# A change to a kernel

A Trainium2 kernel in Tile for eight cores. Each change is traced through the code before it is run; then its result is given, and at the end why.

## The inputs

From the reference program:

~~~python
D_MODEL = 1024
BATCH = 1
SEQ = 512
DEPTH = 1
CHUNK = 64
Q_BLOCK = 128
FOX_HEADS = D_MODEL // 128
FOX_HD = 64
FOX_W = FOX_HEADS * FOX_HD
ML_HEADS = 4
ML_HD = D_MODEL // 8
ML_W = ML_HEADS * ML_HD
CONV_K = 4
N_MEM = 256
X_HEADS = 4
X_HD = D_MODEL // X_HEADS
D_FF = 4 * D_MODEL
N_BRANCH = 2
EPS = 1e-6
SPLIT_SIZES = (FOX_W, FOX_W, FOX_W, FOX_HEADS,
               2 * ML_W, ML_W, ML_W, ML_HEADS, ML_HEADS,
               N_BRANCH * D_MODEL)
IN_WIDTH = sum(SPLIT_SIZES)
SPLIT_POINTS = tuple(int(s) for s in np.cumsum(SPLIT_SIZES)[:-1])
kernel_name = "hybrid_fox_mlstm_gated_trunk"
_drawn_inputs = setup_float32
def setup_float32(seed: int = 0) -> dict:
    key = jax.random.key(0)
    ks = jax.random.split(key, 32)
    f32 = jnp.float32
    def nrm(k, shape, fan_in):
        return jax.random.normal(k, shape, f32) * (fan_in ** -0.5)
    def gain(k, shape):
        return 1.0 + 0.02 * jax.random.normal(k, shape, f32)
    return {
        "x": jax.random.normal(ks[0], (BATCH, SEQ, D_MODEL), f32),
        "mem": jax.random.normal(ks[1], (BATCH, N_MEM, D_MODEL), f32),
        "norm_mix": gain(ks[2], (DEPTH, D_MODEL)),
        "norm_xattn": gain(ks[3], (DEPTH, D_MODEL)),
        "norm_mem": gain(ks[4], (DEPTH, D_MODEL)),
        "norm_mlp": gain(ks[5], (DEPTH, D_MODEL)),
        "w_in": nrm(ks[6], (DEPTH, D_MODEL, IN_WIDTH), D_MODEL),
        "b_fox_f": jax.random.uniform(ks[7], (DEPTH, FOX_HEADS), f32, 2.0, 5.0),
        "b_mlstm_i": 0.1 * jax.random.normal(ks[8], (DEPTH, ML_HEADS), f32),
        "b_mlstm_f": jax.random.uniform(ks[9], (DEPTH, ML_HEADS), f32, 3.0, 6.0),
        "b_gate": 0.01 * jax.random.normal(ks[10], (DEPTH, N_BRANCH * D_MODEL), f32),
        "conv_w": nrm(ks[11], (DEPTH, CONV_K, 2 * ML_W), CONV_K),
        "conv_b": 0.01 * jax.random.normal(ks[12], (DEPTH, 2 * ML_W), f32),
        "mlstm_norm": gain(ks[13], (DEPTH, ML_W)),
        "w_up_fox": nrm(ks[14], (DEPTH, FOX_W, D_MODEL), FOX_W),
        "w_up_mlstm": nrm(ks[15], (DEPTH, ML_W, D_MODEL), ML_W),
        "w_mix_out": nrm(ks[16], (DEPTH, D_MODEL, D_MODEL), D_MODEL),
        "w_xq": nrm(ks[17], (DEPTH, D_MODEL, D_MODEL), D_MODEL),
        "w_xkv": nrm(ks[18], (DEPTH, D_MODEL, 2 * D_MODEL), D_MODEL),
        "w_xo": nrm(ks[19], (DEPTH, D_MODEL, D_MODEL), D_MODEL),
        "w_mlp_in": nrm(ks[20], (DEPTH, D_MODEL, D_FF), D_MODEL),
        "w_mlp_out": nrm(ks[21], (DEPTH, D_FF, D_MODEL), D_FF),
        "norm_final": gain(ks[22], (D_MODEL,)),
    }
def setup_float32(seed=0):
    import zlib
    import numpy as np
    out = dict(_drawn_inputs(seed))
    spreads = {}
    factors = {'norm_mix': 4.647,
     'norm_xattn': 8.0,
     'norm_mem': 8.0,
     'norm_mlp': 9.179,
     'b_mlstm_i': 64.0,
     'b_gate': 8.0,
     'conv_b': 24.327,
     'mlstm_norm': 8.0,
     'norm_final': 22.46}
    for name, (base, spread) in spreads.items():
        noise = np.random.default_rng([zlib.crc32(name.encode()), seed]).standard_normal(out[name].shape)
        drawn = base * np.exp(spread * noise) if base else spread * noise
        out[name] = __import__('jax').numpy.asarray(drawn.astype(out[name].dtype))
    for name, factor in factors.items():
        out[name] = (out[name] * factor).astype(out[name].dtype)
    return out
def setup_inputs():
    return {k: jnp.asarray(v).astype(jnp.bfloat16) for k, v in setup_float32(0).items()}
~~~

## The kernel

This version passes the check below. Parts that the changes do not touch are left out, as marked.

~~~python
from concourse import mybir
import concourse.bass as bass
from concourse.replica_groups import get_cc_xor_peer_info
BF = mybir.dt.bfloat16
F16 = mybir.dt.float16
F32 = mybir.dt.float32
AF = mybir.ActivationFunctionType
ALU = mybir.AluOpType
AX = mybir.AxisListType
G8 = [list(range(8))]
ALL = ("core_a", "core_b", "hbm")
def input_shard_spec():
    return {
        "b_fox_f": (None, ALL),
        "b_mlstm_i": (None, ("core_a", "core_b")),
        "b_mlstm_f": (None, ("core_a", "core_b")),
        "b_gate": (None, ALL),
        "mlstm_norm": (None, ALL),
        "w_mlp_in": (None, None, ("core_b", "hbm")),
        "w_mlp_out": (None, ("core_b", "hbm"), None),
        "w_xq": (None, "hbm", ("core_a", "core_b")),
        "w_xo": (None, ("core_a", "core_b"), "hbm"),
    }
def kernel(tc, ins, outs):
# ... lines 25 to 30 left out
    with ExitStack() as es:
        cst = es.enter_context(tc.tile_pool(name="cst", bufs=1))
        big = es.enter_context(tc.tile_pool(name="big", bufs=1))
        wk = es.enter_context(tc.tile_pool(name="wk", bufs=2))
        ps = es.enter_context(tc.tile_pool(name="ps", bufs=1, space=bass.MemoryType.PSUM))
        def pt_(shape, dt, name, tag, bufs):
            return ps.tile(list(shape), dt, name=name, tag=tag, bufs=bufs)
        def pj(shape=(128, 512), dt=F32, name="pj"):
            return pt_(shape, dt, name, "pj", 2)
        def at(shape=(128, 512), dt=F32, name="at"):
            return pt_(shape, dt, name, "at", 2)
        def tp(shape, dt, name="tp"):
            return pt_(shape, dt, name, "tp", 2)
        def sm(shape, dt=F32, name="sm"):
            return pt_(shape, dt, name, "sm", 1)
        def nm(shape=(128, 512), dt=F32, name="nm"):
            return pt_(shape, dt, name, "nm", 1)
        nc.scalar.preload_act_table_set("natural_log_exp_and_others")
        def POW(ap, n):
            nc.gpsimd.tensor_tensor(out=ap, in0=ap, in1=nhalf[:, 0:n], op=ALU.pow)
        xt = [big.tile([128, 1024], BF, name=f"x{j}") for j in range(4)]
        pra = cst.tile([8, 128], BF, name="pra")
        for j in range(4):
            nc.sync.dma_start(out=xt[j][:], in_=x[j * 128:(j + 1) * 128, :])
            if j == 0:
                nc.sync.dma_start(out=pra[:], in_=ins["norm_mix"][0].rearrange("(k p) -> k p", p=128))
        pid = nc.sync.partition_id()
        head = pid // 2
        wqk = big.tile([128, 8, 128], BF, name="wqk")
        wm = big.tile([128, 8, 128], BF, name="wm")
        NV = 3 + 64 + 128 + 64
        wv = big.tile([128, 8, NV], BF, name="wv", tag="wv")
        wg = big.tile([128, 8, 256], BF, name="wg", tag="wg")
        def win(dst, off, n):
            nc.sync.dma_start(out=dst, in_=w_in[:, :, bass.ds(off, n)])
        win(wv[:, :, 0:1], 1536 + pid, 1)
        win(wv[:, :, 1:2], 3596 + head, 1)
        win(wv[:, :, 2:3], 3592 + head, 1)
        win(wv[:, :, 3:67], 1024 + pid * 64, 64)
        win(wv[:, :, 67:195], 2568 + head * 128, 128)
        win(wv[:, :, 195:259], 3080 + pid * 64, 64)
        prb = cst.tile([48, 128], BF, name="prb")
        for i, n in enumerate(["norm_xattn", "norm_mem", "norm_mlp"]):
            nc.sync.dma_start(out=prb[i * 8:(i + 1) * 8, :], in_=ins[n][0].rearrange("(k p) -> k p", p=128))
        nc.sync.dma_start(out=prb[24:32, :], in_=ins["norm_final"][:].rearrange("(k p) -> k p", p=128))
        nc.sync.dma_start(out=prb[32:34, :], in_=ins["b_gate"][0].rearrange("(k p) -> k p", p=128))
        mt = [big.tile([128, 1024], BF, name=f"m{j}") for j in range(2)]
        for j in range(2):
            nc.sync.dma_start(out=mt[j][:], in_=mem[j * 128:(j + 1) * 128, :])
        win(wm[:], 1544 + (pid % 2) * 512 + head * 128, 128)
        win(wqk[:, :, 0:64], pid * 64, 64)
        win(wqk[:, :, 64:128], 512 + pid * 64, 64)
        def const(shape, dt, val, name, eng=None):
            t = cst.tile(shape, dt, name=name)
            (eng or nc.gpsimd).memset(t[:], val)
            return t
        def ident(dt, name):
            t = const([128, 128], dt, 0.0, name)
            nc.gpsimd.affine_select(out=t[:], in_=t[:], compare_op=ALU.not_equal, fill=1.0, base=0, pattern=[[-1, 128]], channel_multiplier=1)
            return t
        id16 = ident(F16, "id16")
        idb = ident(BF, "idb")
        prc = cst.tile([4, 128], BF, name="prc")
# ... lines 94 to 98 left out
        def zero_bank(t):
            nc.tensor.matmul(t[:], lhsT=zrow[:, 0:128], rhs=zrow[:], start=True, stop=False, skip_group_check=True)
# ... lines 101 to 108 left out
        gb = cst.tile([128, 3], BF, name="gb")
# ... lines 110 to 114 left out
        cb = cst.tile([1, 128], BF, name="cb")
# ... lines 116 to 119 left out
        nc.gpsimd.affine_select(out=pmask[:], in_=pmask[:], compare_op=ALU.is_ge, fill=1e4, base=0, pattern=[[1, 128]], channel_multiplier=-1)
        idf = ident(F32, "idf")
        zero_f = const([128, 1], F32, 0.0, "zero_f")
        gn = cst.tile([128, 64], BF, name="gn")
        gnh = cst.tile([128, 64], F32, name="gnh")
        nc.gpsimd.dma_start(out=gn[:], in_=ins["mlstm_norm"][:, :].to_broadcast([128, 64]))
        qT = big.tile([128, 512], F16, name="qT")
        kT = big.tile([128, 512], F16, name="kT")
# ... lines 128 to 130 left out
        vml = big.tile([128, 4, 129], F16, name="vml")
        nc.gpsimd.memset(vml[:, :, 128:129], 1.0)
        wxkv = big.tile([128, 2, 8, 256], BF, name="wxkv")
        wxk, wxv = wxkv[:, 0], wxkv[:, 1]
        wxq = big.tile([128, 4, 256], BF, name="wxq")
        wxo = big.tile([128, 2, 512], BF, name="wxo")
        xkv = ins["w_xkv"][0].rearrange("(k p) n -> p k n", p=128)
        nc.sync.dma_start(out=wxk, in_=xkv[:, :, bass.ds(head * 256, 256)])
        nc.sync.dma_start(out=wxq[:], in_=ins["w_xq"][0].rearrange("(k p) n -> p k n", p=128))
        win(wg[:], 3600 + pid * 256, 256)
        nc.sync.dma_start(out=wxv, in_=xkv[:, :, bass.ds(1024 + head * 256, 256)])
        nc.sync.dma_start(out=wxo[:], in_=ins["w_xo"][0].rearrange("(k p) n -> p k n", p=128))
        xo_n = big.tile([64, 1024], BF, name="xo_n")
        nc.sync.dma_start(out=xo_n[:], in_=x[bass.ds(pid * 64, 64), :])
        wup = big.tile([128, 8, 1024], BF, name="wup")
        wmix = big.tile([128, 8, 1024], BF, name="wmix")
        w1v = ins["w_mlp_in"][0].rearrange("(k p) n -> p k n", p=128)
        w2v = ins["w_mlp_out"][0].rearrange("(k p) n -> p k n", p=128)
        w1 = [big.tile([128, 8, 256], BF, name=f"w1c{c}") for c in range(4)]
        def load_w1(c):
            nc.sync.dma_start(out=w1[c][:], in_=w1v[:, :, c * 256:(c + 1) * 256])
        par = cst.tile([128, 16], F32, name="par")
        g_mix = par[:, 0:8]
        apid = nc.scalar.partition_id()
        aown = (apid % 2) * 64
        awarm = cst.tile([1, 64], BF, name="awarm")
        dg = cst.tile([128, 4, 128], F16, name="dg")
        xT = big.tile([128, 8, 512], F16, name="xT")
        ssq = cst.tile([128, 4], F32, name="ssq")
        vfx = big.tile([128, 4, 64], F16, name="vfx")
        zn = big.tile([128, 2, 4], F32, name="zn")
        src = big.tile([128, 2, 4], F32, name="src")
        ig = big.tile([128, 2, 4], F32, name="ig")
        nc.vector.memset(ig[:, 0, :], 0.0)
        mo = big.tile([128, 4, 64], F32, name="mo")
        mog = big.tile([128, 4, 64], F32, name="mog")
        ab = big.tile([128, 2, 4], F32, name="ab")
        pab = cst.tile([128, 48], F32, name="pab")
        hbg = cst.tile([128, 2], F32, name="hbg")
        order = ExitStack()
        order.enter_context(tc.manual_schedule(engines={mybir.EngineType.Pool, mybir.EngineType.SP}))
        headsec = ExitStack()
        headsec.enter_context(tc.manual_schedule(engines={mybir.EngineType.PE, mybir.EngineType.Activation, mybir.EngineType.DVE}))
        rr = [wk.tile([128, 1], F32, name="rr", tag="rrx", bufs=4) for _ in range(4)]
        xr = [None] * 4
        xps = [None] * 4
        def sq_(j):
            if j != 1:
                jk = wk.tile([128, 1024], BF, name="jk", tag="jka", bufs=1)
                nc.scalar.activation(out=jk[:], in_=xt[j][:], func=AF.Square, accum_out=ssq[:, j:j + 1])
            else:
                jk = wk.tile([128, 1024], BF, name="jk", tag="jkv", bufs=1)
                nc.vector.scalar_tensor_tensor(out=jk[:], in0=xt[j][:], scalar=1.0, in1=xt[j][:], op0=ALU.mult, op1=ALU.mult, accum_out=ssq[:, j:j + 1])
        def rr_(j):
            nc.scalar.activation(out=rr[j][:], in_=ssq[:, j:j + 1], func=AF.Ln, scale=1.0 / 1024, bias=eps[:])
            nc.scalar.activation(out=rr[j][:], in_=rr[j][:], func=AF.Exp, scale=-0.5)
        def xr_(j):
            xr[j] = wk.tile([128, 1024], F16, name="xr", tag="xr")
            nc.vector.tensor_scalar(out=xr[j][:], in0=xt[j][:], scalar1=rr[j][:], scalar2=None, op0=ALU.mult)
        def xp_(j):
            xps[j] = tp([128, 8, 128], F16, "xtp") if j % 2 == 0 else at([128, 8, 128], F16, "xtp")
            for k in range(8):
                nc.tensor.transpose(xps[j][:, k, :], xr[j][:, k * 128:(k + 1) * 128], id16[:])
        def xT_(j):
            nc.vector.tensor_tensor(out=xT[:, 0:5, j * 128:(j + 1) * 128], in0=xps[j][:, 0:5, :], in1=g_mix[:, 0:5].unsqueeze(2).to_broadcast([128, 5, 128]), op=ALU.mult)
            for k in range(5, 8):
                nc.scalar.activation(out=xT[:, k, j * 128:(j + 1) * 128], in_=xps[j][:, k, :], func=AF.Copy, scale=g_mix[:, k:k + 1])
        nc.scalar.copy(out=awarm[:], in_=onesr[:, bass.ds(aown + 67, 64)])
        nc.scalar.copy(out=awarm[:], in_=onesr[:, bass.ds(131 - aown, 64)])
# ... lines 200 to 202 left out
        sq_(2)
        prt = pj([128, 8], BF, "prt")
        nc.tensor.transpose(prt[:], pra[:], idb[0:8, 0:8])
        xr_(0)
# ... lines 207 to 219 left out
        xp_(3)
        prt = pj([128, 4], BF, "prtc")
        nc.tensor.transpose(prt[:], prc[:], idb[0:4, 0:4])
        xT_(2)
        xT_(3)
        nc.vector.tensor_copy(out=par[:, 8:12], in_=prt[:])
        for i in range(4):
            nc.vector.tensor_scalar(out=dg[:, i, :], in0=id16[:], scalar1=par[:, 8 + i:9 + i], scalar2=None, op0=ALU.mult)
        nc.vector.tensor_scalar(out=gnh[:], in0=gn[:], scalar1=0.5, scalar2=None, op0=ALU.mult)
        pvs = []
        for j in range(4):
            p = (pj if j % 2 == 0 else at)((128, NV), name="pv")
            for k in range(8):
                nc.tensor.matmul(p[:], lhsT=xT[:, k, j * 128:(j + 1) * 128], rhs=wv[:, k, :], start=(k == 0), stop=(k == 7))
            pvs.append(p)
        def evac(j):
            p = pvs[j]
            nc.scalar.copy(out=vfx[:, j, :], in_=p[:, 3:67])
            nc.scalar.copy(out=vml[:, j, 0:64], in_=p[:, bass.ds(aown + 67, 64)])
            nc.scalar.copy(out=vml[:, j, 64:128], in_=p[:, bass.ds(131 - aown, 64)])
        for j in range(4):
# ... lines 241 to 243 left out
            if j < 3:
                evac(j)
        nc.scalar.activation(out=ab[:], in_=zn[:], func=AF.Abs)
        nc.scalar.activation(out=ab[:], in_=ab[:], func=AF.Exp, scale=-1.0)
        nc.scalar.activation(out=ab[:], in_=ab[:], func=AF.Ln, bias=1.0)
        for j in range(3):
            nc.vector.tensor_copy(out=mo[:, j, :], in_=pvs[j][:, 195:259])
        Aall = big.tile([128, 8, 1024], F16, name="Aall", tag="Aall")
        VOall = big.tile([128, 8, 1024], BF, name="VOall", tag="VOall")
        gA = big.tile([128, 8, 2, 64], F16, name="gA")
        yA = big.tile([128, 8, 64], F16, name="yA")
        qk = big.tile([128, 2, 512], F16, name="qk")
        block = ExitStack()
        cc = block.enter_context(tc.collective(replica_groups=G8, shared_outs=[qk[:], yA[:], gA[:], Aall[:], VOall[:]], sems=5))
        def send(i, dst, s_, **kw):
            cc.wait_inc(cc.sems[i], cc.remote_dma_broadcast_einops(dst, s_, remote_sem=cc.sems[i], **kw), acquire=[dst])
        E_ = mybir.EngineType
        shl = big.tile([128, 2, 2, 4], F16, name="shl")
        zc = cst.tile([128, 1], F32, name="zc")
        am = big.tile([128, 2, 4], F32, name="am")
        ahl = big.tile([128, 2, 2, 4], F16, name="ahl")
        Mb = big.tile([128, 512], F32, name="Mb", tag="x1")
        Md = big.tile([128, 4, 128], F32, name="Md")
        mT = big.tile([128, 8, 256], F16, name="mT")
        ssm = cst.tile([128, 2], F32, name="ssm")
        fl = big.tile([128, 4], F32, name="fl")
        fm = big.tile([128, 4, 128], F32, name="fm", tag="x0")
        gS = big.tile([128, 2, 512], F16, name="gS")
        wqT = big.tile([128, 2, 512], BF, name="wqT")
        kTm = big.tile([128, 2, 256], F16, name="kTm")
        vTm = big.tile([128, 2, 256], BF, name="vTm")
        aS = big.tile([128, 4, 256], F16, name="aS")
        rsum = big.tile([128, 4], F32, name="rsum")
        yn = big.tile([128, 4, 128], F16, name="yn")
        yT = big.tile([128, 512], F16, name="yT")
        d = big.tile([128, 4], F32, name="den")
        ssn = big.tile([128, 4], F32, name="ssn")
        u = big.tile([128, 515], F16, name="u")
        nc.gpsimd.memset(u[:, 0:3], 0.0)
        def proj(p, w, ks):
            for k in ks:
                nc.tensor.matmul(p[:], lhsT=w(k), rhs=xT[:, k, :], start=(k == 0), stop=(k == 7))
        sc = 0.25 * 128 ** -0.5
        Eos = {}
        def eo(i):
            n = 384 - 128 * i
            Eo = wk.tile([128, 384], F32, name="Eo", tag="Eo", bufs=3)
            nc.scalar.activation(out=Eo[:, 0:n], in_=Mb[:, (i + 1) * 128:512], func=AF.Exp, scale=-1.0, bias=am[:, 1, i:i + 1])
            Eos[i] = Eo
        W = []
        def mkW(i, s):
            n = 512 - 128 * i
            w = big.tile([128, n], F16, name=f"W{i}")
            if i < 3:
                nc.vector.scalar_tensor_tensor(out=w[:, 128:n], in0=s[:, 128:n], scalar=sc, in1=Eos[i][:, 0:n - 128], op0=ALU.mult, op1=ALU.mult)
            nc.vector.scalar_tensor_tensor(out=w[:, 0:128], in0=s[:, 0:128], scalar=sc, in1=Md[:, i, :], op0=ALU.mult, op1=ALU.mult)
            W.append(w)
        def sml(s, i):
            nc.tensor.matmul(s[:, 0:512 - 128 * i], lhsT=mkT[:, i * 128:(i + 1) * 128], rhs=mqT[:, i * 128:512], start=True, stop=True, skip_group_check=True)
        def sfx(s, j):
            n = 128 * (j + 1)
            nc.tensor.matmul(s[:, j * 128:n], lhsT=id16[:], rhs=negm[:], start=True, stop=False, skip_group_check=True)
            nc.tensor.matmul(s[:, 0:n], lhsT=qT[:, j * 128:(j + 1) * 128], rhs=kT[:, 0:n], start=False, stop=True, skip_group_check=True)
        mxs, prs, pts_, pts = {}, {}, {}, {}
        def mx_(s, j):
            mxs[j] = wk.tile([128, 1], F32, name="mx", bufs=4)
            nc.vector.tensor_reduce(out=mxs[j][:], in_=s[:, 0:128 * (j + 1)], axis=AX.X, op=ALU.max, negate=True)
        def pr_(s, j):
            n = 128 * (j + 1)
            prs[j] = wk.tile([128, 512], F16, name="pr", bufs=4)
            nc.scalar.activation(out=prs[j][:, 0:n], in_=s[:, 0:n], func=AF.Exp, bias=mxs[j][:], accum_out=rsum[:, j:j + 1])
        def ptf(j):
            for i in range(j + 1):
                nc.tensor.transpose(pts_[j][:, i, :], prs[j][:, i * 128:(i + 1) * 128], id16[:])
        def ptc(j):
            pts[j] = wk.tile([128, 4, 128], F16, name="pts", bufs=4)
            if j < 3:
                nc.vector.tensor_copy(out=pts[j][:, 0:j + 1, :], in_=pts_[j][:, 0:j + 1, :])
            else:
                nc.scalar.copy(out=pts[j][:, 0:j + 1, :], in_=pts_[j][:, 0:j + 1, :])
        def odm(j):
            for i in range(j + 1):
                nc.tensor.matmul(od[:, j * 64:(j + 1) * 64], lhsT=pts[j][:, i, :], rhs=vfx[:, i, :], start=False, stop=(i == j), skip_group_check=True)
        def xtp(p, j):
            for k in range(8):
                nc.tensor.transpose(p[:, k, :], xrm[j][:, k * 128:(k + 1) * 128], id16[:])
        def mTc(p, j, q_):
            nc.vector.tensor_tensor(out=mT[:, q_ * 4:q_ * 4 + 4, j * 128:(j + 1) * 128], in0=p[:, q_ * 4:q_ * 4 + 4, :], in1=g_mem[:, q_ * 4:q_ * 4 + 4].unsqueeze(2).to_broadcast([128, 4, 128]), op=ALU.mult)
        def kvm(p, wt, b):
            for k in range(8):
                nc.tensor.matmul(p[:, b, :], lhsT=wt[:, k, b * 128:(b + 1) * 128], rhs=mT[:, k, :], start=(k == 0), stop=(k == 7))
        def kv(wt, dst):
            p = pj((128, 2, 256), name="pkv")
            for b in range(2):
                kvm(p, wt, b)
            nc.scalar.copy(out=dst[:], in_=p[:])
        xrm = [wk.tile([128, 1024], F16, name="xr", tag="xr") for _ in range(2)]
        def xrm_(j):
            nc.vector.tensor_scalar(out=xrm[j][:], in0=mt[j][:], scalar1=ssm[:, j:j + 1], scalar2=None, op0=ALU.mult)
        if True:
            nc.vector.scalar_tensor_tensor(out=src[:], in0=zn[:], scalar=0.0, in1=ab[:], op0=ALU.max, op1=ALU.add)
            nc.vector.tensor_copy(out=shl[:, 0], in_=src[:])
            nc.vector.tensor_tensor(out=shl[:, 1], in0=src[:], in1=shl[:, 0], op=ALU.subtract)
            nc.vector.tensor_scalar(out=zc[:], in0=src[:, 0, 0:1], scalar1=0.0, scalar2=None, op0=ALU.mult)
            pm_ = nm(name="pmx")
            proj(pm_, lambda k: wm[:, k, :], range(8))
            prt2 = pj([128, 34], BF, "prt2")
            nc.tensor.transpose(prt2[:], prb[0:34, :], idb[0:34, 0:34])
            cols = sm([128, 2, 4], name="cols")
            for v in range(2):
                nc.tensor.matmul(cols[:], lhsT=tri1[:], rhs=shl[:, v], start=(v == 0), stop=False, skip_group_check=True)
            for i in range(3):
                for v in range(2):
                    nc.tensor.matmul(cols[:, :, i + 1:4], lhsT=onesh[:], rhs=shl[:, v, :, i:i + 1].to_broadcast([128, 2, 3 - i]), start=False, stop=False, skip_group_check=True)
            nc.scalar.activation(out=awarm[0:1, 0:1], in_=zc[0:1, 0:1], func=AF.Tanh)
            nc.scalar.copy(out=u[:, 3:515], in_=pm_[:])
            evac(3)
# ... lines 361 to 364 left out
            g_xa, g_mem, g_mlp, g_fin = (pab[:, i * 8:(i + 1) * 8] for i in range(4))
            nc.vector.tensor_scalar(out=hbg[:], in0=pab[:, 32:34], scalar1=0.5, scalar2=None, op0=ALU.mult)
            a = pj(name="abc")
            p = pj(name="pqk")
            proj(p, lambda k: wqk[:, k, :], range(2))
            cv = tp([128, 512], F32, "cv")
            nc.tensor.matmul(cv[:], lhsT=cb[:], rhs=onesr[:], start=True, stop=False)
            for t in range(4):
# ... lines 373 to 376 left out
            nc.vector.tensor_copy(out=mo[:, 3, :], in_=pvs[3][:, 195:259])
            nc.scalar.activation(out=mo[:], in_=mo[:], func=AF.Tanh, scale=0.5, bias=zc[:])
            jk = wk.tile([128, 1024], BF, name="jk", tag="jkv", bufs=1)
            nc.vector.scalar_tensor_tensor(out=jk[:], in0=mt[1][:], scalar=1.0, in1=mt[1][:], op0=ALU.mult, op1=ALU.mult, accum_out=ssm[:, 1:2])
            e = wk.tile([128, 512], F32, name="esil", tag="esil")
            nc.scalar.activation(out=e[:], in_=cv[:], func=AF.Tanh, scale=0.5, bias=zc[:])
            jk = wk.tile([128, 1024], BF, name="jk", tag="jka", bufs=1)
            nc.scalar.activation(out=jk[:], in_=mt[0][:], func=AF.Square, accum_out=ssm[:, 0:1])
            nc.vector.scalar_tensor_tensor(out=mog[:], in0=mo[:], scalar=1.0, in1=gnh[:].unsqueeze(1).to_broadcast([128, 4, 64]), op0=ALU.add, op1=ALU.mult)
            proj(p, lambda k: wqk[:, k, :], range(2, 8))
            c = at(name="cbc")
            for i in range(4):
                for v in range(2):
                    nc.tensor.matmul(c[64 + v * 32:96 + v * 32, i * 128:(i + 1) * 128], lhsT=ahl[:, v, 0, i:i + 1].to_broadcast([128, 32]), rhs=id16[:], start=True, stop=True, skip_group_check=True)
            pg0 = tp([128, 512], F32, "pg")
            proj(pg0, lambda k: wg[:, k, 0:128], range(8))
            so = big.tile([128, 512], F16, name="so")
            nc.vector.scalar_tensor_tensor(out=so[:], in0=e[:], scalar=1.0, in1=cv[:], op0=ALU.add, op1=ALU.mult)
            nc.vector.tensor_tensor_scan(Mb[:], a[:], zero_f[:].to_broadcast([128, 512]), 0.0, ALU.max, ALU.max)
            nc.vector.tensor_scalar(out=ssm[:], in0=ssm[:], scalar1=1.0 / 1024, scalar2=1e-6, op0=ALU.mult, op1=ALU.add)
            for arm in tc.SwitchCoreId([E_.Pool], n=128):
                for x_ in (1, 0):
                    peer = get_cc_xor_peer_info(arm.logical, x_, node_id_4=arm.node_id_4)
                    assert peer.peer_dma_mask == 0xFFFF
                    cc.remote_dma(qk[:, arm.logical % 2], so[:], remote_sem=cc.sems[0], pid=peer.peer_pid, routing_id=peer.peer_routing_id, dma_engine_mask=peer.peer_dma_mask)
            cc.wait_inc(cc.sems[0], 32, acquire=[qk[:]])
            mqT, mkT = qk[:, 0], qk[:, 1]
            nc.gpsimd.tensor_copy(out=wup[0:1, 0, 0:1], in_=so[0:1, 0:1])
            nc.sync.dma_start(out=wup[0:64], in_=ins["w_up_fox"][0].rearrange("(r p) n -> p r n", p=64))
            nc.sync.dma_start(out=wup[64:128], in_=ins["w_up_mlstm"][0].rearrange("(r p) n -> p r n", p=64))
            def load_wmix(i, n):
                nc.sync.dma_start(out=wmix[:, i:i + n], in_=ins["w_mix_out"][0].rearrange("(k p) n -> p k n", p=128)[:, i:i + n])
            load_wmix(0, 4)
            load_wmix(4, 2)
            POW(ssm[:], 2)
            nc.gpsimd.tensor_tensor(out=fm[:], in0=Mb[:].rearrange("p (j f) -> p j f", j=4), in1=idf[:].unsqueeze(1).to_broadcast([128, 4, 128]), op=ALU.mult)
            nc.vector.tensor_copy(out=kT[64:128, :], in_=c[64:128, :])
            nc.scalar.activation(out=qT[0:64, :], in_=p[0:64, :], func=AF.Copy, scale=0.125)
            nc.scalar.copy(out=kT[0:64, :], in_=p[64:128, :])
            eo(0)
# ... lines 417 to 419 left out
            eo(2)
            nc.scalar.activation(out=Md[:], in_=Md[:], func=AF.Exp, scale=-1.0)
            nc.scalar.activation(out=gS[:, 0, :], in_=pg0[:], func=AF.Tanh, scale=0.5, bias=hbg[:, 0:1])
            xrm_(0)
            xrm_(1)
# ... lines 425 to 427 left out
            sml(s1, 1)
            s23 = tp((128, 512), F32, "sml")
            sml(s23, 2)
            s3 = s23[:, 256:384]
# ... lines 432 to 435 left out
            den = od[:, 256:260]
            fA = pj(name="sfx")
            fs = [fA, fA[:, 128:384], None, None]
            sfx(fs[0], 0)
            sfx(fs[1], 1)
            fs[2] = pj(name="sfx")
            sfx(fs[2], 2)
            fs[3] = nm(name="sfx")
# ... lines 444 to 450 left out
            mkW(3, s3)
            pg1 = tp([128, 512], F32, "pg")
            proj(pg1, lambda k: wg[:, k, 128:256], range(4))
            xp0 = at([128, 8, 128], F16, "xtp")
# ... lines 455 to 460 left out
            nc.gpsimd.tensor_tensor(out=fl[:], in0=fl[:], in1=ig[:, 1], op=ALU.subtract)
            nc.gpsimd.tensor_scalar(out=fl[:], in0=fl[:], scalar1=40.0, scalar2=None, op0=ALU.min)
            num = pj([128, 4, 128], name="num")
            for j in range(4):
                for i in range(j + 1):
                    nc.tensor.matmul(num[:, j, :], lhsT=W[i][:, (j - i) * 128:(j - i + 1) * 128], rhs=vml[:, i, 0:128], start=(i == 0), stop=(i == j), skip_group_check=True)
                    nc.tensor.matmul(den[:, j:j + 1], lhsT=W[i][:, (j - i) * 128:(j - i + 1) * 128], rhs=vml[:, i, 128:129], start=False, stop=(i == j), skip_group_check=True)
            for j in range(4):
                jk2 = wk.tile([128, 128], BF, name="jk2")
                nc.scalar.activation(out=jk2[:], in_=num[:, j, :], func=AF.Square, accum_out=ssn[:, j:j + 1])
            nc.scalar.activation(out=fl[:], in_=fl[:], func=AF.Exp, scale=2.0, bias=leps[:])
            nc.scalar.activation(out=d[:], in_=den[:], func=AF.Square, scale=1e-3)
            pr_(fs[3], 3)
            pt012 = tp([128, 6, 128], F16, "ptf")
            pts_[0], pts_[1], pts_[2] = pt012[:, 0:1], pt012[:, 1:3], pt012[:, 3:6]
            for j in range(3):
# ... lines 477 to 497 left out
            for k in range(4, 8):
                nc.scalar.activation(out=mT[:, k, 128:256], in_=xp1[:, k, :], func=AF.Copy, scale=g_mem[:, k:k + 1])
            for b in range(2):
                nc.scalar.copy(out=wqT[:, b, :], in_=pwq[:, b].rearrange("p k f -> p (k f)"))
# ... lines 502 to 505 left out
            mTc(xp1, 1, 0)
            pkv = pj((128, 2, 256), name="pkv")
            def kvh(j):
                for b in range(2):
                    for k in range(8):
                        nc.tensor.matmul(pkv[:, b, j * 128:(j + 1) * 128], lhsT=wxk[:, k, b * 128:(b + 1) * 128], rhs=mT[:, k, j * 128:(j + 1) * 128], start=(k == 0), stop=(k == 7), skip_group_check=True)
            kvh(0)
            pyt = tp([128, 512], F16, "pyt")
            for j in range(4):
                nc.tensor.transpose(pyt[:, j * 128:(j + 1) * 128], yn[:, j, :], id16[:])
# ... lines 516 to 519 left out
            proj(pg1, lambda k: wg[:, k, 128:256], range(6, 8))
            nc.scalar.activation(out=gS[:, 1, :], in_=pg1[:], func=AF.Tanh, scale=0.5, bias=hbg[:, 1:2])
            pxo = at([128, 8, 64], BF, "pxo")
            for k in range(8):
                nc.tensor.transpose(pxo[:, k, :], xo_n[:, k * 128:(k + 1) * 128], idb[0:64, 0:64])
            pkw = pj((128, 2, 256), name="pkv")
            send(1, yA[:], yT[:].rearrange("p (s f) -> p s f", s=8), rearrange="R p S f -> S p R f")
            nc.gpsimd.tensor_copy(out=wmix[0:1, 6, 0:1], in_=yT[0:1, 0:1])
            load_wmix(6, 2)
            send(2, gA[:], gS[:].rearrange("p b (s f) -> p b s f", s=8), rearrange="R p b S f -> S p R b f")
            for kk in range(2):
                p = at((128, 2, 256), name="pa") if kk == 0 else nm((128, 2, 256), name="pa")
                for k in range(2):
                    for b in range(2):
                        kb = kk * 2 + k
                        nc.tensor.matmul(p[:, k, :], lhsT=wqT[:, b, kb * 128:(kb + 1) * 128], rhs=kTm[:, b, :], start=(b == 0), stop=(b == 1))
                if kk == 0:
                    nc.scalar.copy(out=aS[:, 0:2, :], in_=p[:])
                else:
                    nc.vector.tensor_copy(out=aS[:, 2:4, :], in_=p[:])
            h0 = big.tile([128, 512], F32, name="h0", tag="x2")
            nc.scalar.copy(out=h0[:], in_=pxo[:].rearrange("p k f -> p (k f)"))
            send(3, Aall[:], aS[:].rearrange("p a b -> p (a b)"), repeat="R p f -> S p R f")
        headsec.close()
        H = (slice(0, 256), slice(256, 512))
        pf = tp((128, 512), F32, "pf")
        pm = tp((128, 512), F32, "pm")
        gf = gA[:, 0:4].rearrange("p r b f -> p (r b f)")
        gm = gA[:, 4:8].rearrange("p r b f -> p (r b f)")
        t1 = big.tile([128, 512], F32, name="t1", tag="x0")
        t2 = big.tile([128, 512], F32, name="t2", tag="x1")
        mg = big.tile([128, 512], F16, name="mg")
        mid = ExitStack()
        mid.enter_context(tc.manual_schedule(engines={E_.PE}))
        def upm(hf):
            for m in range(hf * 4, hf * 4 + 4):
                for r in range(8):
                    nc.tensor.matmul(pf[:, m * 64:(m + 1) * 64], lhsT=wup[0:64, r, m * 128:(m + 1) * 128], rhs=yA[0:64, r, :], start=(r == 0), stop=(r == 7))
                    nc.tensor.matmul(pm[:, m * 64:(m + 1) * 64], lhsT=wup[64:128, r, m * 128:(m + 1) * 128], rhs=yA[64:128, r, :], start=(r == 0), stop=(r == 7))
        def merge(hf):
            s_ = H[hf]
            nc.vector.scalar_tensor_tensor(out=t1[:, s_], in0=gf[:, s_], scalar=1.0, in1=pf[:, s_], op0=ALU.add, op1=ALU.mult)
            nc.vector.scalar_tensor_tensor(out=t2[:, s_], in0=gm[:, s_], scalar=1.0, in1=pm[:, s_], op0=ALU.add, op1=ALU.mult)
            nc.vector.tensor_tensor(out=mg[:, s_], in0=t1[:, s_], in1=t2[:, s_], op=ALU.add)
# ... lines 564 to 570 left out
        voS = big.tile([128, 2, 512], BF, name="voS")
        for mb in range(2):
            p = at(name="pvo")
            for b in range(2):
                nc.tensor.matmul(p[:], lhsT=vTm[:, b, mb * 128:(mb + 1) * 128], rhs=wxo[:, b, :], start=(b == 0), stop=(b == 1))
            (nc.scalar.copy if mb == 0 else nc.vector.tensor_copy)(out=voS[:, mb, :], in_=p[:])
        send(4, VOall[:], voS[:].rearrange("p a b -> p (a b)"), repeat="R p f -> S p R f")
        block.close()
        for c in range(3):
            nc.gpsimd.tensor_copy(out=w1[c][0:1, 0, 0:1], in_=Aall[0:1, 0, 0:1])
            load_w1(c)
        w2 = big.tile([128, 8, 1024], BF, name="w2", tag="wup")
        ph = [nm((128, 256), name="ph"), at((128, 256), name="ph")]
        for h_ in range(2):
            nc.tensor.matmul(ph[h_][:], lhsT=zrow[:, 0:128], rhs=zrow[:, 0:256], start=True, stop=False, skip_group_check=True)
        for hf in range(2):
            for m in range(8):
                for k in range(hf * 4, hf * 4 + 4):
                    nc.tensor.matmul(ph[m // 4][:, (m % 4) * 64:(m % 4 + 1) * 64], lhsT=wmix[:, k, m * 128:(m + 1) * 128], rhs=mg[:, k * 64:(k + 1) * 64], start=False, stop=(k == 7), skip_group_check=True)
        def load_w2(i):
            nc.sync.dma_start(out=w2[:, :, i * 512:(i + 1) * 512], in_=w2v[:, :, i * 512:(i + 1) * 512])
        h1 = big.tile([128, 512], F32, name="h1", tag="m0")
        hn = big.tile([128, 8, 64], F16, name="hn")
        sq = big.tile([128, 512], BF, name="sq1", tag="sq")
        def bc3(ap, n, f):
            return ap.unsqueeze(2).to_broadcast([128, n, f])
        def v3(ap):
            return ap.rearrange("p (k f) -> p k f", f=64)
        for hf in range(2):
            s_ = H[hf]
            nc.vector.scalar_tensor_tensor(out=h1[:, s_], in0=ph[hf][:], scalar=0.5, in1=h0[:, s_], op0=ALU.mult, op1=ALU.add)
            nc.vector.tensor_tensor(out=hn[:, hf * 4:hf * 4 + 4, :], in0=v3(h1[:, s_]), in1=bc3(g_xa[:, hf * 4:hf * 4 + 4], 4, 64), op=ALU.mult)
            nc.scalar.activation(out=sq[:, s_], in_=h1[:, s_], func=AF.Square)
        pl = [at((128, 256), name="pl") for _ in range(2)]
        Av = Aall[:].rearrange("p (h j) (k m) -> p h j k m", j=2, k=4)
        pls = sm([128, 1], name="pls")
        def plm(a_, ks):
            for k in ks:
                for hh in range(2):
                    nc.tensor.matmul(pl[a_][hh * 64:(hh + 1) * 64, :], lhsT=hn[:, k, :], rhs=Av[:, 2 * hh + a_, k // 4, k % 4, :], start=(k == 0), stop=(k == 7), skip_group_check=True)
# ... lines 611 to 616 left out
        plm(1, range(4, 8))
        po = [nm((128, 256), name="po"), pj((128, 256), name="po")]
        for h_ in range(2):
            nc.tensor.matmul(po[h_][:], lhsT=zrow[:, 0:128], rhs=zrow[:, 0:256], start=True, stop=False, skip_group_check=True)
        warm = pj(name="warm")
        for i in range(5):
            nc.tensor.matmul(warm[:], lhsT=id16[:], rhs=Aall[:, 0, 0:512], start=True, stop=True)
        r1 = big.tile([128, 1], F32, name="r1")
        nc.vector.tensor_scalar(out=r1[:], in0=pls[:], scalar1=256.0 / 1024, scalar2=256e-6, op0=ALU.mult, op1=ALU.add)
        POW(r1[:], 1)
        mx = big.tile([128, 2], F32, name="mxx")
        pe = big.tile([128, 512], F16, name="pe", tag="x3")
        pb = big.tile([128, 512], BF, name="pb")
        smx = big.tile([128, 2], F32, name="smx")
        PT = big.tile([128, 4, 128], BF, name="PT")
# ... lines 632 to 636 left out
        for a_ in range(2):
            s_ = H[a_]
            o_ = slice(a_, a_ + 1)
            nc.scalar.activation(out=pe[:, s_], in_=pl[a_][:], func=AF.Exp, scale=r1[:], bias=mx[:, o_], accum_out=smx[:, o_])
            nc.vector.reciprocal(out=smx[:, o_], in_=smx[:, o_])
            nc.vector.tensor_scalar(out=pb[:, s_], in0=pe[:, s_], scalar1=smx[:, o_], scalar2=None, op0=ALU.mult)
            ppt = tp([128, 2, 128], BF, "ppt")
            for i in range(2):
                nc.tensor.transpose(ppt[:, i, :], pb[:, (a_ * 2 + i) * 128:(a_ * 2 + i + 1) * 128], idb[:])
# ... lines 646 to 654 left out
        h2 = big.tile([128, 512], F32, name="h2", tag="m1")
        hn2 = big.tile([128, 8, 64], BF, name="hn2")
        sq = big.tile([128, 512], BF, name="sq2", tag="sq")
        for hf in range(2):
            s_ = H[hf]
            nc.vector.tensor_tensor(out=h2[:, s_], in0=po[hf][:], in1=h1[:, s_], op=ALU.add)
            nc.vector.tensor_tensor(out=hn2[:, hf * 4:hf * 4 + 4, :], in0=v3(h2[:, s_]), in1=bc3(g_mlp[:, hf * 4:hf * 4 + 4], 4, 64), op=ALU.mult)
            nc.scalar.activation(out=sq[:, s_], in_=h2[:, s_], func=AF.Square)
        hP = big.tile([128, 3, 8, 64], BF, name="hP", tag="wv")
        oP = big.tile([128, 3, 512], BF, name="oP")
        oS = big.tile([128, 3, 512], BF, name="oS", tag="wg")
        aT = big.tile([128, 4, 8, 64], BF, name="aT", tag="mT")
        yG = [big.tile([128, 8, 256], BF, name=f"yG{c}", tag=("Aall", "VOall")[c]) for c in range(2)]
        h3 = big.tile([128, 512], F32, name="h3", tag="x0")
        hg = big.tile([128, 512], F32, name="hg", tag="x1")
        sq3 = big.tile([128, 512], BF, name="sq3", tag="x2")
        r2 = big.tile([128, 64], F32, name="r2")
        r2b = r2[:].unsqueeze(1).to_broadcast([128, 4, 64])
        outv = out[0].rearrange("(r p) (h c n) -> c h p r n", p=64, h=2, c=2)
        p1s = [(pj if t % 2 == 0 else at)((128, 8, 64), name="p1") for t in range(4)]
        def part1(t, src_, fs_, ks_=range(8), first=True):
            for f in fs_:
                for k in ks_:
                    nc.tensor.matmul(p1s[t][:, f, :], lhsT=w1[f // 2][:, k, (f % 2) * 128:(f % 2 + 1) * 128], rhs=src_[:, k, :], start=(first and k == 0), stop=(k == 7), skip_group_check=not first)
        def relu2(t):
            rl = wk.tile([128, 8, 64], F32, name="rl", tag="esil")
            nc.scalar.activation(out=rl[:], in_=p1s[t][:], func=AF.Relu)
            nc.vector.tensor_tensor(out=aT[:, t], in0=rl[:], in1=p1s[t][:], op=ALU.mult)
        with tc.collective(replica_groups=G8, shared_outs=[hP[:], oP[:]] + [t_[:] for t_ in yG], sems=9) as cc:
            def send_peers(i, todo):
                for arm in tc.SwitchCoreId([mybir.EngineType.Pool], n=128):
                    for x_, dst, s_ in todo:
                        peer = get_cc_xor_peer_info(arm.logical, x_ + 1, node_id_4=arm.node_id_4)
                        assert peer.peer_dma_mask == 0xFFFF
                        cc.remote_dma(dst, s_, remote_sem=cc.sems[i + x_], pid=peer.peer_pid, routing_id=peer.peer_routing_id, dma_engine_mask=peer.peer_dma_mask)
                for x_, dst, s_ in todo:
                    cc.wait_inc(cc.sems[i + x_], 16, acquire=[dst])
            send_peers(0, [(x_, hP[:, x_], hn2[:]) for x_ in range(3)])
            nc.gpsimd.tensor_copy(out=w1[3][0:1, 0, 0:1], in_=hn2[0:1, 0, 0:1])
            load_w1(3)
            for i in range(2):
                nc.gpsimd.tensor_copy(out=w2[0:1, 0, i * 512:i * 512 + 1], in_=hn2[0:1, 0, 0:1])
                load_w2(i)
            def part2(x_):
                ps_ = [tp((128, 512), F32, "p2")] * 2 if x_ < 2 else [tp((128, 256), F32, "p2") for _ in range(2)]
                for h_ in range(2):
                    for m in range(4 * h_, 4 * h_ + 4):
                        o_ = m if x_ < 2 else m % 4
                        for f in range(8):
                            nc.tensor.matmul(ps_[h_][:, o_ * 64:(o_ + 1) * 64], lhsT=w2[:, f, m * 128:(m + 1) * 128], rhs=aT[:, x_ + 1, f, :], start=(f == 0), stop=(f == 7))
                    if x_ == 2:
                        nc.scalar.copy(out=oS[:, x_, H[h_]], in_=ps_[h_][:])
                        send_peers(3 + h_, [(x_, oP[:, x_, H[h_]], oS[:, x_, H[h_]])])
                if x_ < 2:
                    nc.scalar.copy(out=oS[:, x_], in_=ps_[0][:])
                    send_peers(3, [(x_, oP[:, x_], oS[:, x_])])
            with tc.manual_schedule(engines={mybir.EngineType.PE}):
                nc.tensor.matmul(p1s[0][:].rearrange("p k f -> p (k f)"), lhsT=zrow[:, 0:128], rhs=zrow[:], start=True, stop=False, skip_group_check=True)
                for kh in range(2):
                    part1(0, hn2, range(6), range(4 * kh, 4 * kh + 4), False)
                pq = nm([128, 64], name="pq")
                pq2 = sm([128, 1], name="pq2")
                e3 = big.tile([128, 1], F32, name="e3")
                for k in range(8):
                    nc.tensor.matmul(pq[:], lhsT=onesb[:], rhs=sq[:, k * 64:(k + 1) * 64], start=(k == 0), stop=(k == 7))
                nc.vector.tensor_scalar(out=r2[:], in0=pq[:], scalar1=1.0 / 1024, scalar2=1e-6, op0=ALU.mult, op1=ALU.add)
                for h_ in range(2):
                    nc.vector.tensor_tensor(out=v3(h2[:, H[h_]]), in0=v3(h2[:, H[h_]]), in1=r2b, op=ALU.mult)
                for q_ in range(2):
                    for k in range(8):
                        nc.tensor.matmul(pq2[q_ * 64:(q_ + 1) * 64, :], lhsT=sq[:, k * 64:(k + 1) * 64], rhs=onesb[:, 0:1], start=(k == 0), stop=(k == 7), skip_group_check=True)
                nc.vector.tensor_scalar(out=e3[:], in0=pq2[:], scalar1=1.0 / 1024, scalar2=1e-6, op0=ALU.mult, op1=ALU.add)
                nc.vector.tensor_tensor(out=e3[:], in0=e3[:], in1=e3[:], op=ALU.mult)
                nc.vector.tensor_scalar(out=e3[:], in0=e3[:], scalar1=1e-6, scalar2=None, op0=ALU.mult)
                part1(1, hP[:, 0], range(6))
                part1(2, hP[:, 1], range(6))
                part1(0, hn2, range(6, 8), range(8), False)
                relu2(0)
                part1(1, hP[:, 0], range(6, 8))
                relu2(1)
                part1(2, hP[:, 1], range(6, 8))
                relu2(2)
                part1(3, hP[:, 2], range(8))
                relu2(3)
                for x_ in range(3):
                    part2(x_)
                po_ = [at((128, 256), name="p2o") for _ in range(2)]
                for h_ in range(2):
                    p = po_[h_]
                    nc.tensor.matmul(p[:], lhsT=zrow[:, 0:128], rhs=zrow[:, 0:256], start=True, stop=False, skip_group_check=True)
                    for m in range(4):
                        for f in range(8):
                            nc.tensor.matmul(p[:, m * 64:(m + 1) * 64], lhsT=w2[:, f, (h_ * 4 + m) * 128:(h_ * 4 + m + 1) * 128], rhs=aT[:, 0, f, :], start=False, stop=False, skip_group_check=True)
                    for x_ in range(2):
                        nc.tensor.matmul(p[:], lhsT=idb[:], rhs=oP[:, x_, H[h_]], start=False, stop=False, skip_group_check=True)
                prr = sm([128, 1], name="prr")
                pyo = pj((128, 512), name="pyo")
                def fold(h_):
                    p = po_[h_]
                    nc.tensor.matmul(p[:], lhsT=idb[:], rhs=oP[:, 2, H[h_]], start=False, stop=True, skip_group_check=True)
                    nc.vector.tensor_tensor(out=h3[:, H[h_]], in0=p[:], in1=h2[:, H[h_]], op=ALU.add)
                    nc.scalar.activation(out=sq3[:, H[h_]], in_=h3[:, H[h_]], func=AF.Square)
                    nc.vector.tensor_tensor(out=v3(hg[:, H[h_]]), in0=v3(h3[:, H[h_]]), in1=bc3(g_fin[:, 4 * h_:4 * h_ + 4], 4, 64), op=ALU.mult)
                def sums(h_):
                    for kk in range(4 * h_, 4 * h_ + 4):
                        for q_ in range(2):
                            nc.tensor.matmul(prr[q_ * 64:(q_ + 1) * 64, :], lhsT=sq3[:, kk * 64:(kk + 1) * 64], rhs=onesb[:, 0:1], start=(kk == 0), stop=(kk == 7), skip_group_check=True)
                def turn(h_):
                    for k in range(4):
                        kk = h_ * 4 + k
                        nc.tensor.transpose(pyo[h_ * 64:(h_ + 1) * 64, k * 128:(k + 1) * 128], hg[:, kk * 64:(kk + 1) * 64], idf[:])
                fold(0)
                fold(1)
                sums(0)
                turn(0)
                sums(1)
                turn(1)
            r3 = wk.tile([128, 1], F32, name="r3")
            nc.vector.scalar_tensor_tensor(out=r3[:], in0=prr[:], scalar=1.0 / 1024, in1=e3[:], op0=ALU.mult, op1=ALU.add)
            POW(r3[:], 1)
            yR = [big.tile([128, 256], BF, name=f"yR{c}") for c in range(2)]
            nc.vector.tensor_scalar(out=yR[0][:], in0=pyo[:, H[0]], scalar1=r3[:], scalar2=None, op0=ALU.mult)
            nc.scalar.activation(out=yR[1][:], in_=pyo[:, H[1]], func=AF.Copy, scale=r3[:])
            incs = [cc.remote_dma_broadcast_einops(yG[c][:], yR[c][:], remote_sem=cc.sems[7 + c], repeat="R p f -> S p R f") for c in range(2)]
            for c in range(2):
                cc.wait_inc(cc.sems[7 + c], incs[c], acquire=[yG[c][:]])
            for c in range(2):
                for h_ in range(2):
                    (nc.sync if h_ == 0 else nc.scalar).dma_start(out=outv[c, h_], in_=yG[c][h_ * 64:(h_ + 1) * 64])
        order.close()
~~~

## The check

Each version is built for the chip and then run in the instruction-level simulator with its race detector on. The run must end, and the outputs must be finite and agree with the reference within bounds. A version can fail by a data race, a semaphore race, a deadlock, NaN or inf, wrong values, a read of memory that it has not written, or a refusal by the build. The simulator fills memory that was never written with NaN and refuses most reads of bytes that still belong to an earlier tile. Tile gives a tile its slot at its first write; tiles of one tag take their slots in the order in which the code first writes them, while other ready work may be reordered; a deadlock over slots is found when the kernel is built.

## Change 1, to the kernel above

~~~diff
--- before.py
+++ after.py
@@ -748,7 +748,7 @@
                     for x_ in range(2):
                         nc.tensor.matmul(p[:], lhsT=idb[:], rhs=oP[:, x_, H[h_]], start=False, stop=False, skip_group_check=True)
                 prr = sm([128, 1], name="prr")
-                pyo = pj((128, 512), name="pyo")
+                pyo = [pj((128, 256), name="pyo"), tp((128, 256), F32, name="pyo")]
                 def fold(h_):
                     p = po_[h_]
                     nc.tensor.matmul(p[:], lhsT=idb[:], rhs=oP[:, 2, H[h_]], start=False, stop=True, skip_group_check=True)
@@ -759,26 +759,32 @@
                     for kk in range(4 * h_, 4 * h_ + 4):
                         for q_ in range(2):
                             nc.tensor.matmul(prr[q_ * 64:(q_ + 1) * 64, :], lhsT=sq3[:, kk * 64:(kk + 1) * 64], rhs=onesb[:, 0:1], start=(kk == 0), stop=(kk == 7), skip_group_check=True)
-                def turn(h_):
-                    for k in range(4):
-                        kk = h_ * 4 + k
-                        nc.tensor.transpose(pyo[h_ * 64:(h_ + 1) * 64, k * 128:(k + 1) * 128], hg[:, kk * 64:(kk + 1) * 64], idf[:])
+                def turn(c, h_):
+                    for k in range(2):
+                        kk = h_ * 4 + c * 2 + k
+                        nc.tensor.transpose(pyo[c][h_ * 64:(h_ + 1) * 64, k * 128:(k + 1) * 128], hg[:, kk * 64:(kk + 1) * 64], idf[:])
                 fold(0)
                 fold(1)
                 sums(0)
-                turn(0)
                 sums(1)
-                turn(1)
+                for c in range(2):
+                    for h_ in range(2):
+                        turn(c, h_)
             r3 = wk.tile([128, 1], F32, name="r3")
             nc.vector.scalar_tensor_tensor(out=r3[:], in0=prr[:], scalar=1.0 / 1024, in1=e3[:], op0=ALU.mult, op1=ALU.add)
             POW(r3[:], 1)
             yR = [big.tile([128, 256], BF, name=f"yR{c}") for c in range(2)]
-            nc.vector.tensor_scalar(out=yR[0][:], in0=pyo[:, H[0]], scalar1=r3[:], scalar2=None, op0=ALU.mult)
-            nc.scalar.activation(out=yR[1][:], in_=pyo[:, H[1]], func=AF.Copy, scale=r3[:])
-            incs = [cc.remote_dma_broadcast_einops(yG[c][:], yR[c][:], remote_sem=cc.sems[7 + c], repeat="R p f -> S p R f") for c in range(2)]
-            for c in range(2):
-                cc.wait_inc(cc.sems[7 + c], incs[c], acquire=[yG[c][:]])
-            for c in range(2):
-                for h_ in range(2):
-                    (nc.sync if h_ == 0 else nc.scalar).dma_start(out=outv[c, h_], in_=yG[c][h_ * 64:(h_ + 1) * 64])
+            nc.vector.tensor_scalar(out=yR[0][:], in0=pyo[0][:], scalar1=r3[:], scalar2=None, op0=ALU.mult)
+            nc.scalar.activation(out=yR[1][:], in_=pyo[1][:], func=AF.Copy, scale=r3[:])
+            for arm in tc.SwitchCoreId([mybir.EngineType.Pool, mybir.EngineType.SP, mybir.EngineType.Activation], n=128):
+                r = arm.logical % 8
+                peer = get_cc_xor_peer_info(arm.logical, r, node_id_4=arm.node_id_4)
+                for c in range(2):
+                    cc.remote_dma(yG[c][:, r], yR[c][:], remote_sem=cc.sems[7 + c], pid=peer.peer_pid, routing_id=peer.peer_routing_id, dma_engine_mask=peer.peer_dma_mask)
+                if r == 0:
+                    tot = sum(bin(get_cc_xor_peer_info(arm.logical, q, node_id_4=arm.node_id_4).peer_dma_mask).count("1") for q in range(8))
+                    for c in range(2):
+                        cc.wait_inc(cc.sems[7 + c], tot, acquire=[yG[c][:]])
+                        for h_ in range(2):
+                            (nc.sync if h_ == 0 else nc.scalar).dma_start(out=outv[c, h_], in_=yG[c][h_ * 64:(h_ + 1) * 64])
         order.close()
~~~

### Trace

1. The diff, hunk by hunk.
 - `pyo` changes from one 512-column "pj" tile to two 256-column fp32 tiles, one tagged "pj" and one tagged "tp".
 - `turn(h_)` becomes `turn(c, h_)`, and all four calls come after `sums(1)`.
 - The two `yR` evacuations read `pyo[0][:]` and `pyo[1][:]`.
 - The two `remote_dma_broadcast_einops` calls become one `remote_dma` per column half inside a `SwitchCoreId` over Pool, SP and Activation.
 - `wait_inc` on `cc.sems[7 + c]` and the output DMAs move under `if r == 0`.

2. PSUM slots. Does the new "tp" tile wait on something later than itself? The "tp" tag has two slots. `part2` writes one tile for `x_` = 0, one for 1, and two for 2. Each is read by a `nc.scalar.copy` into `oS`, which comes before `pyo` in program order and needs nothing from `pyo`. The new tile is a fifth one and takes a slot after the first half of `x_` = 2 is copied. The "pj" tile `pyo[0]` follows `p1s[0]` and `p1s[2]`, whose last readers are in `relu2`. There is no cycle. A 256-column fp32 tile is 1 KiB in a 2 KiB bank.

3. Transpose indices. The old code put block `kk = h_*4 + k'` at rows `h_*64`, columns `k'*128`, and sent columns `H[c]`, so `k' = 2c + k`. The new code uses `kk = h_*4 + c*2 + k` and puts it at columns `k*128` of `pyo[c]`.
 - First trip, c=0, h=0, k=0: kk=0, columns 0 to 64 of `hg`, old column 0 of half 0.
 - Middle trip, c=0, h=1, k=1: kk=5, rows 64 to 127, columns 128 to 255; the old code had k'=1 there.
 - Last trip, c=1, h=1, k=1: kk=7, old k'=3, columns 384 to 511, which are columns 128 to 255 of `H[1]`.
 The layout is the same. Each output is [64,128] in fp32 from an fp32 `hg` and `idf`, which is legal on the PE. All 128 rows and 256 columns of both tiles are written before they are read.

4. Do the regrouped PE instructions disturb accumulation? `prr` is in tag "sm", which has its own bank; `sums(0)` sets start at kk=0 and `sums(1)` continues to kk=7 with no other start in that bank. The transposes write other banks. The page on PSUM in the Trainium skill says that a starting matmul clears bits only in its own bank and written quadrants, so the `prr` partial sums are safe. `fold(1)` still precedes every read of `hg` columns 256 to 511.

5. Bank conflict. Formerly VectorE and ScalarE both read one `pyo` bank. Now `pyo[0]` is read only by VectorE and `pyo[1]` only by ScalarE, in separate live tiles and so separate banks. The PE transposes into each come before by a tracked dependency on the tile. This closes.

6. Who receives what? `peer = get_cc_xor_peer_info(arm.logical, r)` with `r = arm.logical % 8`. For logical 0 the peer is 0; for 3 it is 3^3 = 0; for 7 it is 0. All eight cores send to core 0, into `yG[c][:, r]`. Each writes a [128,256] bf16 slice from a [128,256] `yR[c]`. Slots 0 to 7 are each written once, so they do not overlap. The all-gather has become a gather to core 0.

7. Semaphore arithmetic. On core 0, `sems[7]` receives one transfer from each of eight senders. `tot` sums the set bits of the masks for q = 0 to 7. With masks of 0xFFFF, which the printed asserts demand for x = 0 to 3, eight transfers give 8 × 16 = 128. Could the masks for q = 4 to 7 be smaller? Then the sum follows the masks, counted from core 0 towards q while the senders use q towards 0; both are pairs of the same XOR distance, but their equality rests on a function not printed. The wait needs the full total, so no subset of increments can meet it. `sems[8]` is separate. Other `sems` (0 to 6) are used by `send_peers`: 0 to 2, then 3 to 5, then 4 + 2 = 6 for the second half. None reaches 7.

8. Is `yG` on core 0 ready when a peer writes it? It takes tags "Aall" and "VOall", whose last readers are in the cross attention. `yG` stands in `shared_outs` of the second collective, as it did before, and a sender reaches this point only after three peer exchanges within that collective. The destination tile, its declaration and its engine are unchanged; the number of targets shrinks. The internal ready handshake is not printed.

9. Output ordering on core 0. `wait_inc(..., acquire=[yG[c][:]])` is on Pool; the `nc.sync` and `nc.scalar` DMAs read `yG[c]` after it in the same arm. All three engines are listed in `SwitchCoreId`, so both issuing queues have the arm. Tile tracks the acquire as a write and orders the reads behind it. For c = 0 both DMAs cover rows 0 to 63 and 64 to 127; for c = 1 likewise. `outv[c, h]` is covered whole.

10. Do seven cores now leave something unread or unwritten? On cores 1 to 7 `yG` is neither written nor read, and `sems[7]` and `sems[8]` are neither incremented nor waited on, so nothing hangs there. Their `out`, however, is no longer written at all; before, every core wrote the full output. If the check reads a copy from every core, seven of them hold unwritten bytes. Whether the output is taken from core 0 or from all is decided outside the printed lines (lines 25 to 30 are left out as well), so this stays an open risk and not a finding.

11. Is the mixed arm legal? `remote_dma` in an arm is already used with Pool; `wait_inc` and `dma_start` in an arm are new. The source `yR[c]` is written in full by VectorE and ScalarE before the switch. Tile conditionals hold instructions of several engines, so no printed rule refuses it.

12. Weighing. Indices, slots, banks and increments all close. The riskiest new access is the output DMA from `yG` on core 0, closed by `cc.wait_inc(cc.sems[7 + c], tot, acquire=[yG[c][:]])`, which waits for all eight senders. What remains is the unwritten `out` on cores 1 to 7, which would show as NaN if those copies are compared. The expectation is a pass, with real doubt over that point.

Verdict before the run: it passes the check (chance of passing: 60 in 100).

### Result

The version passed the check.

## Why change 1 passed

A near version read memory that it had not written, or went out of bounds:

~~~text
concourse.bass_interp.WorkerFailure: Worker process crashed during simulation: 4 (exit code 1), 5 (exit code 1), 6 (exit code 1), 7 (exit code 1), 8 (exit code 1)
Worker 4 raised RuntimeError: Attempt to read data for sbuf tensor yG0_1461 (id: 155) accessed memory that's potentially conflicting with
- Aall_399 (line 251, id: 78)
(The other workers' errors are in this exception's `raised`, and on stderr.)
~~~

From that version to this one (the hunks that bear on the fault; one other is left out):

~~~diff
--- before.py
+++ after.py
@@ -760,21 +760,22 @@
                         for q_ in range(2):
                             nc.tensor.matmul(prr[q_ * 64:(q_ + 1) * 64, :], lhsT=sq3[:, kk * 64:(kk + 1) * 64], rhs=onesb[:, 0:1], start=(kk == 0), stop=(kk == 7), skip_group_check=True)
-                def turn(h_):
-                    for k in range(4):
-                        kk = h_ * 4 + k
-                        nc.tensor.transpose(pyo[h_ * 64:(h_ + 1) * 64, k * 128:(k + 1) * 128], hg[:, kk * 64:(kk + 1) * 64], idf[:])
+                def turn(c, h_):
+                    for k in range(2):
+                        kk = h_ * 4 + c * 2 + k
+                        nc.tensor.transpose(pyo[c][h_ * 64:(h_ + 1) * 64, k * 128:(k + 1) * 128], hg[:, kk * 64:(kk + 1) * 64], idf[:])
                 fold(0)
                 fold(1)
                 sums(0)
                 sums(1)
-                turn(0)
-                turn(1)
+                for c in range(2):
+                    for h_ in range(2):
+                        turn(c, h_)
             r3 = wk.tile([128, 1], F32, name="r3")
             nc.vector.scalar_tensor_tensor(out=r3[:], in0=prr[:], scalar=1.0 / 1024, in1=e3[:], op0=ALU.mult, op1=ALU.add)
             POW(r3[:], 1)
             yR = [big.tile([128, 256], BF, name=f"yR{c}") for c in range(2)]
-            nc.vector.tensor_scalar(out=yR[0][:], in0=pyo[:, H[0]], scalar1=r3[:], scalar2=None, op0=ALU.mult)
-            nc.scalar.activation(out=yR[1][:], in_=pyo[:, H[1]], func=AF.Copy, scale=r3[:])
-            for arm in tc.SwitchCoreId([mybir.EngineType.Pool], n=128):
+            nc.vector.tensor_scalar(out=yR[0][:], in0=pyo[0][:], scalar1=r3[:], scalar2=None, op0=ALU.mult)
+            nc.scalar.activation(out=yR[1][:], in_=pyo[1][:], func=AF.Copy, scale=r3[:])
+            for arm in tc.SwitchCoreId([mybir.EngineType.Pool, mybir.EngineType.SP, mybir.EngineType.Activation], n=128):
                 r = arm.logical % 8
                 peer = get_cc_xor_peer_info(arm.logical, r, node_id_4=arm.node_id_4)
@@ -785,6 +786,5 @@
                     for c in range(2):
                         cc.wait_inc(cc.sems[7 + c], tot, acquire=[yG[c][:]])
-            for c in range(2):
-                for h_ in range(2):
-                    (nc.sync if h_ == 0 else nc.scalar).dma_start(out=outv[c, h_], in_=yG[c][h_ * 64:(h_ + 1) * 64])
+                        for h_ in range(2):
+                            (nc.sync if h_ == 0 else nc.scalar).dma_start(out=outv[c, h_], in_=yG[c][h_ * 64:(h_ + 1) * 64])
         order.close()
~~~

The likeliest break was the read of `yG` on cores other than the gathering one. In the near version the output DMAs stood after the switch, so every core ran them. There only the core with `r == 0` receives the peers' slices; on the others nothing writes `yG[c]`, whose slot has tag "Aall" or "VOall". Workers 4 to 8 crashed, and worker 4's message names `yG0_1461` conflicting with `Aall_399`: the read met bytes of the earlier tile.

The version here moves `(nc.sync if h_ == 0 else nc.scalar).dma_start(...)` under `if r == 0:` and lists SP and Activation in `SwitchCoreId`, so the read exists only where eight senders fill `yG[c][:, r]`, r = 0 to 7. `cc.wait_inc(cc.sems[7 + c], tot, acquire=[yG[c][:]])` executes nothing by default; it makes this core's later reads of `yG[c]`, those two DMAs, wait for `tot`. The deciding rule is the checker's refusal to read bytes that still belong to an earlier tile, stated under "The check" and reported by the message. The `pyo` split keeps the layout: kk = 4h + 2c + k.

On a chip. No chip run of this version is shown, and a pass in the simulator leaves that open.

The trace in hindsight. Step 9 decided it, with step 10: the DMAs sit in the arm, behind the acquire, and cores 1 to 7 do not read `yG`.

Step 9's "`wait_inc(..., acquire=[yG[c][:]])` is on Pool" is false: by default it executes nothing and holds no engine; later accesses to `yG[c]` wait.

Step 10's "`sems[7]` and `sems[8]` are neither incremented nor waited on" also misses: the join of the switch pads the arms that announced nothing up to the largest total, and every announced count is waited for at the end of the kernel. Its conclusion stands, since the run ended.

Step 2's "takes a slot after the first half of `x_` = 2 is copied" holds: with two slots, tiles 1 and 3 share one and 2 and 4 the other, so a fifth follows tile 3, which is that first half.

The pass settles step 10's doubt: unwritten `out` on the other cores does not fail the check. Step 7's masks for q = 4 to 7 and step 8's ready handshake rested on lines not printed.

To carry over. When an all-gather becomes a gather to one core, check that every read of the gathered buffer sits in the arm of the core that receives it, after the `wait_inc` that acquires it.
